# A change to a kernel

A Trainium2 kernel in raw Bass for eight cores. Each change is traced through the code before it is run; then its result is given, and at the end why.

## The inputs

From the reference program:

~~~python
D_MODEL = 2048
BATCH = 1
SEQ = 512
DEPTH = 2
DEC_BATCH = 8
DEC_SEQ = 4
PAST_LEN = 2048
PAGE_SIZE = 128
D_MIX = D_MODEL
HEAD_DIM = 64
D_ATT = D_MIX // 2
N_HEADS = D_ATT // HEAD_DIM
N_KV_HEADS = 4
GROUP = N_HEADS // N_KV_HEADS
D_KV = N_KV_HEADS * HEAD_DIM
WINDOW = 128
ROPE_THETA = 10000.0
D_POOL = D_MIX // 4
POOL_WINDOWS = (2, 4, 8, 16)
N_POOL_GROUPS = len(POOL_WINDOWS)
POOL_GROUP_DIM = D_POOL // N_POOL_GROUPS
POOL_HIST = max(POOL_WINDOWS) - 1
D_SGU = D_MIX - D_ATT - D_POOL
CHUNK = 128
N_SGU_HEADS = 4
SGU_HEAD_DIM = D_SGU // N_SGU_HEADS
SPLIT_SIZES = (D_ATT, D_KV, D_KV, D_ATT, D_POOL, D_POOL, D_SGU, D_SGU, D_SGU)
D_IN = sum(SPLIT_SIZES)
EPS = 1e-6
kernel_name = "hymba_swa_pool_sgu_step"
_drawn_inputs = setup_inputs
def setup_inputs(seed: int = 0) -> dict:
    key = jax.random.key(seed)
    ks = jax.random.split(key, 16)
    nrm = jax.random.normal
    win = min(WINDOW, PAST_LEN)
    return {
        "x_prompt": nrm(ks[0], (BATCH, SEQ, D_MODEL), jnp.float32),
        "x_sample": nrm(ks[1], (DEC_BATCH, DEC_SEQ, D_MODEL), jnp.float32),
        "cache_k": nrm(ks[2], (DEPTH, DEC_BATCH, win, N_KV_HEADS, HEAD_DIM), jnp.float32),
        "cache_v": nrm(ks[3], (DEPTH, DEC_BATCH, win, N_KV_HEADS, HEAD_DIM), jnp.float32),
        "state_pool": nrm(ks[4], (DEPTH, DEC_BATCH, POOL_HIST, D_POOL), jnp.float32),
        "w_in": nrm(ks[5], (DEPTH, D_MODEL, D_IN), jnp.float32) * D_MODEL ** -0.5,
        "w_out": nrm(ks[6], (DEPTH, D_MIX, D_MODEL), jnp.float32) * D_MIX ** -0.5,
        "norm_pre": 1.0 + 0.1 * nrm(ks[7], (DEPTH, D_MODEL), jnp.float32),
        "norm_post": 1.0 + 0.1 * nrm(ks[8], (DEPTH, D_MODEL), jnp.float32),
        "attn_sinks": 0.5 * nrm(ks[9], (DEPTH, N_HEADS), jnp.float32),
        "pool_w": nrm(ks[10], (DEPTH, N_POOL_GROUPS, POOL_GROUP_DIM, POOL_GROUP_DIM), jnp.float32) * POOL_GROUP_DIM ** -0.5,
        "pool_scale": 1.0 + 0.1 * nrm(ks[11], (DEPTH, D_POOL), jnp.float32),
        "sgu_ln_g": 1.0 + 0.1 * nrm(ks[12], (DEPTH, D_SGU), jnp.float32),
        "sgu_ln_b": 0.02 * nrm(ks[13], (DEPTH, D_SGU), jnp.float32),
        "sgu_w": nrm(ks[14], (DEPTH, N_SGU_HEADS, CHUNK, CHUNK), jnp.float32) * CHUNK ** -0.5,
        "sgu_b": 1.0 + 0.1 * nrm(ks[15], (DEPTH, N_SGU_HEADS, CHUNK), jnp.float32),
    }
def setup_inputs(seed=0):
    import zlib
    import numpy as np
    out = dict(_drawn_inputs(seed))
    spreads = {}
    factors = {'attn_sinks': 6.083, 'sgu_ln_b': 2.77}
    for name, (base, spread) in spreads.items():
        noise = np.random.default_rng([zlib.crc32(name.encode()), seed]).standard_normal(out[name].shape)
        drawn = base * np.exp(spread * noise) if base else spread * noise
        out[name] = __import__('jax').numpy.asarray(drawn.astype(out[name].dtype))
    for name, factor in factors.items():
        out[name] = (out[name] * factor).astype(out[name].dtype)
    return out
~~~

## The kernel

This version passes the check below. Parts that the changes do not touch are left out, as marked.

~~~python
from contextlib import ExitStack
import numpy as np
import concourse.bass as bass
from concourse import mybir
F32 = mybir.dt.float32
F32R = mybir.dt.float32r
ALU = mybir.AluOpType
ACT = mybir.ActivationFunctionType
AX_X = mybir.AxisListType.X
P = 128
CORES = 8
D = 2048
KT = D // P
DEPTH = 2
SEQ = 512
CB = SEQ // CORES
WIN = 128
HB = WIN // CB
DT = 4
# ... lines 20 to 30 left out
NCOL = SMP + DT
F = (WIN, 2 * WIN)
SLOTS = (HB + 1, 1)
JG = (0, HB)
NF = tuple(NCOL - f for f in F)
NFMAX = NF[0]
KEYS = WIN + CB
PADH = HIST + 1
EXT = tuple(PADH + s * CB + PADH + DT for s in SLOTS)
VS_LEAD, XB_LEAD = CB, PADH
NB = 56
KV0, VS0, Q0, XB0, U0, GB0, GC0, GA0, OUT0 = 0, 4, 8, 16, 20, 24, 28, 32, 40
COL = {VS0: 4096, Q0: 0, XB0: 2560, U0: 3584, GB0: 3072, GC0: 4608, GA0: 1536}
KV_COLS = (1280, 1408, 1024, 1152)
OUT_ORDER = list(range(8, 16)) + list(range(0, 8))
HK = KT // 2
RAW1, RAW2 = 5, 10
HS = (3, 5)
LEAD = (1, 2)
NZ = 4
A0, S0, PM0 = (16, 20), (16, 22), (24, 26)
# ... lines 52 to 65 stand in the diff
    return (n - Q0) // 4
def done_at(l, n):
    if not grouped(l, n):
        return n
    return n - n % 4 + 4 if GA0 <= n < OUT0 else n + 4
def unit_at(l, m, after):
    u, rest = divmod(m - after[l] - A0[l], UNIT_EVERY[l])
    return u if rest == 0 and 0 <= u < UNITS[l] else None
EVAC, GATE, GATED, MIXS = ([{} for _ in range(DEPTH)] for _ in range(4))
for _l in range(DEPTH):
    for _n in range(VS0, NB):
        if _n < OUT0 or not grouped(_l, _n):
            EVAC[_l].setdefault(done_at(_l, _n), []).append(_n)
        if GB0 <= _n < OUT0:
            _g = max(done_at(_l, _n) + 2 - _l, SILU_AT[_l] + (_n - GB0) // 2 if _n < GC0 else 0)
            GATE[_l].setdefault(max(done_at(_l, _n) + 1, SILU_AT[_l]), []).append(_n)
            GATED[_l].setdefault(min(_g, OUT0 + _l), []).append(_n)
            MIXS[_l].setdefault(min(_g + 1, OUT0 + _l), []).append(_n - GB0)
STEPS = [done_at(l, NB - 4) + 4 - 3 * l for l in range(DEPTH)]
SPLITS = [(l, n, hf) for l in range(DEPTH) for n in range(NB) for hf in range(2) if l == 0 or grouped(l, n)]
# ... lines 86 to 91 left out
HALVES = [(l, n, hf) for l in range(DEPTH) for n in range(VS0, NB) for hf in range(2)
          if (2 * (n % 4) + hf < 7 if grouped(l, n) else hf == 0)]
def side_plan(l):
    plan = {}
    def at(n, k, key):
        plan.setdefault((n, k), []).append(key)
    s = SLOTS[l]
    a0, s0 = A0[l], S0[l]
    at(*((VS0, 2), (KV0, 12))[l], ("xsum", 0))
    for i in range((s + HB + 1) // 2):
        at(VS0 + 1, 1, ("vt", i))
    for j in range(s):
        at(9 + j, 13, ("ln", j))
    at(12, 13, ("lns", 0))
    for u in range(UNITS[l]):
        at(a0 + u * UNIT_EVERY[l], -1, ("sc", u))
        at(a0 + u * UNIT_EVERY[l] + TURN_AT[l], 8 if u else 13, ("tp", u))
# ... lines 109 to 116 stand in the diff
        at(done_at(l, GC0 + h), 4, ("sg", h))
    if l < DEPTH - 1:
        at(NB - 1, KT, ("ysum", 0))
    else:
        for q in range(4):
            at(14 + 2 * q, 8, ("xt", q))
    return plan
def first_col(l, n):
    if n < VS0:
        return F[l] - WIN
    if VS0 <= n < Q0:
        return F[l] - VS_LEAD
    if XB0 <= n < U0:
# ... lines 130 to 133 left out
def duals(n):
    return sum(dual(0, i) for i in range(n + 1))
LANDS, BEFORE = {}, {}
_last, _uses = {}, {}
for _l in range(DEPTH):
    for _m in range(2 * NB):
        _slot = _m % (RAW1, RAW2)[_l]
        _at = (_l,) + divmod(_m, 2)
        LANDS[_at], BEFORE[_at] = (_slot, _uses.get(_slot, 0) + 1), _last.get(_slot)
        _last[_slot], _uses[_slot] = _at, _uses.get(_slot, 0) + 1
def side_bank(l, kind, i):
    return {"sc": i % 2, "vt": i, "tp": 2, "ss": (3 * i, i)[l], "spt": 2, "spv": 3, "pm": (i + 1 - l) % 2, "sg": i % 2}.get(kind, 3)
PLANS = [side_plan(l) for l in range(DEPTH)]
SIDE = {}
_turn = [0] * 4
for _l in range(DEPTH):
    for _n, _k in sorted(PLANS[_l]):
        for _key in PLANS[_l][(_n, _k)]:
            _b = side_bank(_l, *_key)
            SIDE[(_l,) + _key] = (_b, _turn[_b])
            _turn[_b] += 1
def program(nc, xt, w_units, cos_t, sin_t, mask_t, smask_t, inv_t, wmask_t, tri_t, ident_t, g_pre_t, g_post_t, g_row,
            kc, vc, kc_rows, vc_rows, state_t, sink_t, ssink_t, pool_w, pscale_t, ln_g, ln_b, wt_t, wts_t, bs_t,
            y_out, k_out, v_out, pool_out, vn_out, nk_s, nv_s):
    with ExitStack() as ctx:
# ... lines 159 to 164 left out
        mix = sb("mix", [P, KT, NFMAX])
        w = [sb(f"w{j}", [P, HK, P])[:, :, :] for j in range(RAW1)]
# ... lines 167 to 169 left out
        h = sb("h", [P, KT, NFMAX])
        with ExitStack() as groups:
            h2 = groups.enter_context(nc.sbuf_tensor("h2", [P, KT, 2, XB_LEAD + NF[1]], F32R))
        x_tok = h[0:NF[1], :, :].rearrange("p t n -> p (t n)")[:, 0:D]
        g_tok = sb("g_tok", [P, 2 * KT * (XB_LEAD + NF[1])])[0:NF[1], 0:D]
        for parts, n in ((w_hi, "w_hi"), (w_lo, "w_lo")):
            parts += [sb(f"{n}{j}", [P, HK, P], F32R) for j in range(HS[0], HS[1])]
        sb("layer1_rest", [P, 2 * KT * NCOL - KT * NFMAX - 2 * KT * (XB_LEAD + NF[1]) - 2 * (HS[1] - HS[0]) * HK * P])
        cos, sin, rms, acc = (sb(n, [P, NCOL]) for n in ("cos", "sin", "rms", "acc"))
        turn_t = sb("turn", [P, 2, NCOL])
        cosr, sinr = turn_t[:, 0, :], turn_t[:, 1, :]
        mask = sb("mask", [P, SLOTS[0], KEYS])
        smask = sb("smask", [NH, WIN + DT])
        inv = sb("inv", [P, 4, NFMAX])
        wmask = sb("wmask", [P, SLOTS[0], CB])
# ... lines 185 to 188 left out
        kct = sb("kct", [P, 2, WIN + DT])
# ... lines 190 to 193 left out
        wt, wts = sb("wt", [P, 4, SLOTS[0], CB]), sb("wts", [DT, 4, DT])
        bs = sb("bs", [P, 4, NFMAX])
        vz, krot = sb("vz", [P, 2, NCOL]), sb("krot", [P, 2, NCOL])
# ... lines 197 to 217 left out
        with ExitStack() as second:
            zt = second.enter_context(nc.sbuf_tensor("zt", [P, 4 * P], F32))
# ... lines 220 to 227 left out
        y_tok = [v_tok[0:NF[1], 2 * q:2 * q + 2, :].rearrange("p e n -> p (e n)") for q in range(3)] + [zt[0:NF[1], :]]
        y_junk = sq[0:NF[1], :, :].rearrange("p e n -> p (e n)")[:, 0:4 * P]
        y_sums, y_inv = sb("y_sums", [P, 4]), sb("y_inv", [P, 3])
        Z = [ctx.enter_context(nc.psum_tensor(f"z{j}", [P, 512], F32)) for j in range(NZ)]
        B = [ctx.enter_context(nc.psum_tensor(f"side{j}", [P, 512], F32)) for j in range(4)]
        x_in = [sem(f"x_in{q}") for q in range(len(XCHUNKS) - 1)]
        w_first, hi_first, lo_first = sem("w_first"), sem("hi_first"), sem("lo_first")
        w_landed = [sem(f"w_landed{j}") for j in range(RAW2)]
        tab_in, rot_in, ident_in, g_in, att_in, mix_in, out_done, y_done = (sem(n) for n in (
            "tab_in", "rot_in", "ident_in", "g_in", "att_in", "mix_in", "out_done", "y_done"))
        set_up, kv_used, half_used, z_ready, z_free, evac_done = (sem(n) for n in (
            "set_up", "kv_used", "half_used", "z_ready", "z_free", "evac_done"))
# ... lines 240 to 242 left out
        w_hi_ready, w_split, h_hi_ready, mix_hi_ready, mix_ready = (sem(n) for n in (
            "w_hi_ready", "w_split", "h_hi_ready", "mix_hi_ready", "mix_ready"))
        h_ready, sq_ready, acc_done, x_sum_done = sem("h_ready"), sem("sq_ready"), sem("acc_done"), sem("x_sum_done")
        yg_ready, upd_ready, x_ready, x_ready_v = sem("yg_ready"), sem("upd_ready"), sem("x_ready"), sem("x_ready_v")
        y_squared, y_total, y_rms, y_inv_ready, g_tok_in = (sem(n) for n in ("y_squared", "y_total", "y_rms", "y_inv_ready", "g_tok_in"))
        side_full = [sem(f"side_full{j}") for j in range(4)]
        side_free = [sem(f"side_free{j}") for j in range(4)]
        kv_raw, k_ready, kct_ready = sem("kv_raw"), sem("k_ready"), sem("kct_ready")
        max_ready, exp_ready, den_ready, norm_ready = (sem(n) for n in ("max_ready", "exp_ready", "den_ready", "norm_ready"))
        smax_ready, sexp_ready, sprob_ready = sem("smax_ready"), sem("sexp_ready"), sem("sprob_ready")
        wt_ready, pooled_ready = sem("wt_ready"), sem("pooled_ready")
        var_ready, std_ready, vn_ready = sem("var_ready"), sem("std_ready"), sem("vn_ready")
        silu_ready, gate_done = sem("silu_ready"), sem("gate_done")
# ... lines 256 to 267 left out
        class Sides:
# ... lines 269 to 272 left out
            def wait_free(self, *key):
                b, turn = SIDE[(self.l,) + key]
                if turn:
                    self.eng.wait_ge(side_free[b], turn)
            def wait_full(self, *key):
                b, turn = SIDE[(self.l,) + key]
                self.eng.wait_ge(side_full[b], turn + 1)
            def wait_read(self, *key):
                b, turn = SIDE[(self.l,) + key]
                self.eng.wait_ge(side_free[b], turn + 1)
            def filled(self, ins, *key):
                ins.then_inc(side_full[SIDE[(self.l,) + key][0]], 1)
            def freed(self, ins, *key):
                ins.then_inc(side_free[SIDE[(self.l,) + key][0]], 1)
        def gate_slot(l, n):
            return zr[:, n % GATES, 0:NF[l]]
        def gate_tile(n):
            return n - GA0 if n >= GA0 else n - GB0 + 8
        def evacuated(eng, l, n):
            if n in (2, 3):
                eng.wait_ge(k_ready, l * 2 + n - 1)
            else:
                eng.wait_ge(evac_done, l * (NB - 2) + (n + 1 if n < 2 else n - 1))
        def projected(eng, l, n):
            eng.wait_ge(z_ready, l * NB + (n - n % 4 + 4 if grouped(l, n) else n + 1))
# ... lines 298 to 304 left out
        def used(eng, l, n, hf):
            if n < VS0 and 2 * n + hf < 2 * VS0 - 1:
                eng.wait_ge(kv_used, l * (2 * VS0 - 1) + 2 * n + hf + 1)
            elif n < VS0:
                eng.wait_ge(z_ready, l * NB + VS0)
            elif (l, n, hf) in HALVES:
                eng.wait_ge(half_used, HALVES.index((l, n, hf)) + 1)
            elif grouped(l, n):
                eng.wait_ge(group_done, group(n) + 1)
            else:
                eng.wait_ge(z_ready, l * NB + n + 1)
        def low_ready(eng, at):
            eng.wait_ge(w_split, SPLITS.index(at) + 1)
        def mixed(l, i, part):
            if l:
                return mix2[:, i, part, :]
            if i < HK:
                return hs[:, 2 * i:2 * i + 2, part, 0:NFMAX // 2]
            return mix_late[:, i - HK, part, :]
        def mixer(l, i):
            t = mixes[l][:, OUT_ORDER[i], 0:NF[l]]
            return t.rearrange("p (a n) -> p a n", a=2) if l == 0 and i < HK else t
        def group_bank(n):
            return Z[group(n) % 2] if n < OUT0 else Z[group(n) - group(OUT0)]
# ... lines 329 to 331 left out
        def x_square(t):
            return sq_flat[:, t % 3 * NF[0]:(t % 3 + 1) * NF[0]]
        def y_at(n):
            return mix[:, n, 0:NF[0]]
        @block.sync
        def _(sp):
            def load_tables():
                for dst, src in ((mask[:, :, :], mask_t), (smask[:, :], smask_t), (wmask[:, :, :], wmask_t), (tri[:, :], tri_t),
                                 (inv[:, :, :].rearrange("p g n -> p (g n)"), inv_t.rearrange("g n -> (g n)").partition_broadcast(P)),
                                 (g_post[:, :], g_post_t)):
                    sp.dma_start(dst, src).then_inc(tab_in, 16)
            def load_turn():
                sp.dma_start(cos[:, :], cos_t).then_inc(rot_in, 16)
                sp.dma_start(sin[:, :], sin_t).then_inc(rot_in, 16)
                sp.dma_start(ident[:, :], ident_t).then_inc(ident_in, 16)
            def load_attention(l):
                for dst, src in ((kct[:, :, 0:WIN], kc[l]), (cv[:, :], vc[l]), (sink[:, :, :], sink_t[l]), (ssink[:, :], ssink_t[l])):
                    sp.dma_start(dst, src).then_inc(att_in, 16)
            def load_pooling(l):
                c0 = EXT[l] - DT - HIST
                for dst, src in ((ext[l][:, :, c0:c0 + HIST], state_t[l]),
# ... lines 353 to 364 stand in the diff
                slot, _ = LANDS[(l, n, hf)]
                before = BEFORE[(l, n, hf)]
                if before in SPLITS:
                    low_ready(sp, before)
                elif before:
                    used(sp, *before)
                elif slot >= RAW2 - 2:
                    sp.wait_ge(x_ready, KT)
                src = w_units[l, n, :, hf * HK * P:(hf + 1) * HK * P].rearrange("p (t c) -> p t c", c=P)
                if (l, n, hf) == (0, 0, 0):
# ... lines 375 to 400 stand in the diff
                        load_attention(0)
                    if l == 0 and n == VS0 + 2:
                        load_pooling(0)
                        load_spatial(0)
# ... lines 405 to 423 stand in the diff
                            sp.dma_start(g_tok[r0:r1, :], g_row.partition_broadcast(r1 - r0)).then_inc(g_tok_in, 16)
                    for hf in range(2):
                        m = 2 * n + hf
                        c = m + (m > 0)
# ... lines 428 to 439 stand in the diff
            for l in range(DEPTH):
                side = Sides(pe, l)
                s, f, nf, ub = SLOTS[l], F[l], NF[l], UBASE[l]
                kv0 = f - WIN
                def turn(out, src):
                    return pe.transpose(out, src, ident[0:src.shape[0], 0:src.shape[0]])
                def keep_warm(count):
                    for _ in range(count):
                        pe.matmul(B[2][:, 0:CB], ones[:, :], ones[:, 0:CB], start=True, stop=True)
                def xsum(_):
                    if l == 0:
                        pe.wait_ge(acc_done, KT - 1)
# ... lines 452 to 454 left out
                def x_turn(q):
                    pe.wait_ge(x_ready, (DEPTH - 1) * KT)
                    for j in range(4):
                        mm = turn(side.bank("xt", q)[0:nf, j * P:(j + 1) * P], x[:, 4 * q + j, f:NCOL])
                    return mm
                def ysum(_):
                    pe.wait_ge(acc_done, (l + 1) * ADDS)
                    pe.matmul(side.bank("ysum", 0)[:, 0:nf], ones[:, :], acc[:, 0:nf], start=True, stop=False)
# ... lines 463 to 465 left out
                    return pe.matmul(side.bank("ysum", 0)[:, 0:nf], ones[:, :], sq[:, (KT - 1) % 2, 0:nf], start=False, stop=True)
                def v_turn(i):
# ... lines 468 to 471 left out
                    for e in (2 * i, 2 * i + 1):
# ... lines 473 to 479 left out
                        for t in range(2):
                            mm = turn(o[0:size, (e % 2) * 256 + t * P:(e % 2) * 256 + (t + 1) * P], vz[:, t, c0:c0 + size])
                    return mm
                def scores(u):
                    g, j = divmod(u, s)
# ... lines 485 to 487 left out
                    for hp in range(2):
                        mm = pe.matmul(side.bank("sc", u)[:, hp * KEYS:(hp + 1) * KEYS],
                                       q_rot[p0:p0 + HD, g // 2, j, 2 * hp:2 * hp + 2, :].rearrange("p e q -> p (e q)"),
                                       krot[p0:p0 + HD, g // 2, kv0 + j * CB:kv0 + j * CB + KEYS], start=True, stop=True)
                    return mm
                def turn_probs(u):
                    pe.wait_ge(norm_ready, ub + u + 1)
                    o = side.bank("tp", u)
                    for hp in range(2):
                        turn(o[:, hp * P:(hp + 1) * P], prob[:, u % 2, hp, 0:P])
                        mm = turn(o[0:CB, 256 + hp * P:256 + (hp + 1) * P], prob[:, u % 2, hp, P:KEYS])
                    return mm
                def values(u):
                    g, j = divmod(u, s)
# ... lines 502 to 507 left out
                def sample_scores(i):
                    evacuated(pe, l, XB0 - 1)
                    pe.wait_ge(att_in, 16 * NATT * (l + 1))
                    pe.wait_ge(kct_ready, l + 1)
                    for t in range(2):
                        mm = pe.matmul(side.bank("ss", i)[0:NH, t * (WIN + DT):(t + 1) * (WIN + DT)],
                                       q_smp[i * HD:(i + 1) * HD, t, :, :].rearrange("p e t -> p (e t)"), kct[i * HD:(i + 1) * HD, t, :], start=True, stop=True)
                    return mm
                def sample_turn(_):
                    pe.wait_ge(sprob_ready, l + 1)
                    o = side.bank("spt", 0)
# ... lines 519 to 522 left out
                def sample_values(_):
                    side.wait_read("spt", 0)
# ... lines 525 to 531 left out
                def pool_mix(g):
                    pe.wait_ge(pooled_ready, l * 4 + g + 1)
                    pe.wait_ge(mix_in, 16 * NMIX * (l + 1))
# ... lines 535 to 544 left out
                def spatial(hh):
                    pe.wait_ge(vn_ready, sum(SLOTS[:l + 1]) + l + 1)
# ... lines 547 to 553 left out
                def side_jobs(n, k):
                    for key in PLANS[l].get((n, k), ()):
                        side.wait_free(*key)
# ... lines 557 to 584 left out
                def group_turn(q):
# ... lines 586 to 589 left out
                    for j in range(4):
                        turn(turned(n + j), zt[0:c, j * P:(j + 1) * P]).then_inc(z_ready, 1)
# ... lines 592 to 667 left out
        def _(act):
# ... lines 669 to 671 left out
            def split(l, n, hf):
                if (l, n, hf) not in SPLITS:
                    return
                slot, use = LANDS[(l, n, hf)]
                c = 0
                if (l, n, hf) == (0, 0, 0):
                    act.wait_ge(w_first, 16)
                    c = VS0
                    act.activation(w_hi[0][:, 0:c, :], w[slot][:, 0:c, :], ACT.Copy).then_inc(hi_first, 1)
                act.wait_ge(w_landed[slot], 16 * use)
                if SHARER[(l, n, hf)]:
                    used(act, *SHARER[(l, n, hf)])
                act.activation(w_hi[WHERE[(l, n, hf)]][:, c:HK, :], w[slot][:, c:HK, :], ACT.Copy).then_inc(w_hi_ready, 1)
# ... lines 685 to 691 left out
            def split_mixer(l, i):
                act.wait_ge(gate_done, l * KT + i + 1)
                act.activation(mixed(l, i, 0), mixer(l, i), ACT.Copy).then_inc(mix_hi_ready, 1)
            for l in range(DEPTH):
                side = Sides(act, l)
                s, f, nf, ub = SLOTS[l], F[l], NF[l], UBASE[l]
                kv0 = f - WIN
                def root(key, dst, src):
                    side.wait_full(key, 0)
# ... lines 701 to 706 left out
                def exps(u):
                    act.wait_ge(max_ready, ub + u + 1)
# ... lines 709 to 717 left out
                def swap_query(n):
                    act.wait_ge(z_free, duals(n))
                    for q in range(4):
                        a, b = q * 32, (q ^ 1) * 32
                        act.activation(zz[a:a + 32, 1, 0:nf], zz[b:b + 32, 0, 0:nf], ACT.Copy).then_inc(q_swapped, 1)
                def swap_key(t):
# ... lines 724 to 726 left out
                    for q in range(4):
                        a, b = q * 32, (q ^ 1) * 32
                        act.activation(ksw[a:a + 32, t, kv0:NCOL], krot[b:b + 32, t, kv0:NCOL], ACT.Copy).then_inc(k_swapped, 1)
                def attended(u):
                    g, j = divmod(u, s)
# ... lines 732 to 753 left out
                def sample_probs_out():
                    side.wait_full("spt", 0)
                    o = side.bank("spt", 0)
                    act.activation(pst[:, 0, :], o[:, 0:NKV * NH], ACT.Copy)
                    side.freed(act.activation(pst[0:DT, 1, :], o[0:DT, NKV * NH:2 * NKV * NH], ACT.Copy), "spt", 0)
                def sample_attended():
                    side.wait_full("spv", 0)
                    for e in range(2):
                        o = side.bank("spv", 0)[0:HD, 0:NKV * NH].rearrange("p (i e t) -> p i e t", e=2, t=DT)[:, :, e, :]
                        ins = act.activation(mixes[l][e * HD:(e + 1) * HD, 0:8, nf - DT:nf], o, ACT.Copy)
                    side.freed(ins, "spv", 0)
# ... lines 765 to 767 left out
                for t in range(KT):
                    gain = g_pre[:, l * KT + t:l * KT + t + 1]
                    if l == 0:
                        if t == 0:
                            act.wait_ge(g_in, 16)
                        if t in XCHUNKS:
                            act.wait_ge(x_in[XCHUNKS.index(t)], 16)
                        act.activation(hs[:, t, 0, :], x[:, t, :], ACT.Copy, scale=gain).then_inc(h_hi_ready, 1)
                        if t in SPLIT_AFTER:
                            split(0, *divmod(SPLIT_AFTER.index(t), 2))
                        if t >= 3:
                            act.wait_ge(acc_done, t - 2)
                        act.activation((acc if t == 0 else sq[:, t % 2, :])[:, kv0:NCOL], x[:, t, kv0:NCOL], ACT.Square).then_inc(sq_ready, 1)
                    else:
                        act.wait_ge(x_ready, (l - 1) * KT + t + 1)
                        act.activation(h[:, t, :], x[:, t, kv0:NCOL], ACT.Copy, scale=gain).then_inc(h_ready, 1)
                        if t >= 4:
# ... lines 785 to 801 stand in the diff
                    act.activation(dst, Z[n][:, 0:NCOL - kv0], ACT.Copy).then_inc(kv_raw, 1)
                    if l == 0 and n == 1:
                        split(l, VS0 + 1, 0)
                if l == 0:
                    root("xsum", rms[:, kv0:NCOL], side.bank("xsum", 0)[:, kv0:NCOL])
                for m in range(VS0, STEPS[l]):
                    if l and m % 4 == 0 and Q0 < m <= OUT0:
                        q = group(m) - 1
                        act.wait_ge(group_done, q + 1)
                        if q:
                            act.wait_ge(z_ready, l * NB + Q0 + 4 * q)
                        c = NCOL - first_col(l, Q0 + 4 * q)
                        act.activation(zt[0:c, :], Z[q % 2][0:c, :], ACT.Copy).then_inc(zt_ready, 1)
                    if l and m % 4 == 0 and m > OUT0:
                        q = m // 4 - 1 - OUT0 // 4
                        act.wait_ge(group_done, group(m))
                        if q:
                            act.wait_ge(y_squared, q)
                        act.activation(y_junk, group_bank(m - 4)[0:nf, :], ACT.Square, accum_out=y_sums[0:nf, q:q + 1]).then_inc(y_squared, 1)
                    if l == 0 and m > VS0:
                        split(l, m + LEAD[l], 0)
                    if l == 0 and Q0 < m <= XB0:
# ... lines 824 to 838 left out
                    if l:
                        split(l, m + LEAD[l], 0)
                    if l or m != OUT0:
                        split(l, m + LEAD[l], 1)
# ... lines 843 to 851 left out
                    if m == VS0 + 3:
                        evacuated(act, l, 3)
                        act.activation(kct[:, :, WIN:WIN + DT], krot[:, :, SMP:NCOL], ACT.Copy).then_inc(kct_ready, 1)
                    g = m - PM0[l]
                    if 0 <= g < 4:
                        act.wait_ge(mix_in, 16 * NMIX * (l + 1))
                        side.wait_full("pm", g)
                        side.freed(act.activation(mixes[l][:, 8 + g, 0:nf], side.bank("pm", g)[:, 0:nf], ACT.Copy, scale=pscale[:, g:g + 1]), "pm", g)
                    q = (m - 15) / 2
                    if l == DEPTH - 1 and q in range(4):
                        q = int(q)
                        side.wait_full("xt", q)
                        side.freed(act.activation(x_tok[:, q * 4 * P:(q + 1) * 4 * P], side.bank("xt", q)[0:nf, :], ACT.Copy), "xt", q)
# ... lines 865 to 888 left out
                    for n in [n for n in EVAC[l].get(m, ()) if n >= OUT0]:
# ... lines 890 to 893 left out
                        act.activation(acc[:, 0:nf] if i == 0 else sq[:, i % 2, 0:nf], y_at(i), ACT.Square).then_inc(sq_ready, 1)
                if l < DEPTH - 1:
                    root("ysum", rms[:, 0:nf], side.bank("ysum", 0)[:, 0:nf])
                else:
                    act.wait_ge(y_total, 1)
                    act.activation(y_inv[0:nf, 1:2], y_inv[0:nf, 0:1], ACT.Sqrt, bias=eps[0:nf, 0:1], scale=1.0 / D).then_inc(y_rms, 1)
                    act.wait_ge(y_inv_ready, 1)
                    act.wait_ge(yg_ready, 3)
                    act.activation(y_tok[2], y_tok[2], ACT.Copy, scale=y_inv[0:nf, 2:3]).then_inc(y_scaled, 1)
        @block.vector
        def _(dve):
            own = Own(dve, own_v)
            def split(l, n, hf):
                at = (l, n, hf)
                if at in SPLITS:
                    c = 0
                    if at == (0, 0, 0):
                        c = VS0
                        dve.wait_ge(hi_first, 1)
                        dve.tensor_tensor(w_lo[0][:, 0:c, :], w[LANDS[at][0]][:, 0:c, :], w_hi[0][:, 0:c, :].bitcast(F32), ALU.subtract).then_inc(lo_first, 1)
                    dve.wait_ge(w_hi_ready, SPLITS.index(at) + 1)
                    dve.tensor_tensor(w_lo[WHERE[at]][:, c:HK, :], w[LANDS[at][0]][:, c:HK, :], w_hi[WHERE[at]][:, c:HK, :].bitcast(F32), ALU.subtract
                                      ).then_inc(w_split, 1)
# ... lines 917 to 919 left out
            def normalise_y(t):
                dve.scalar_tensor_tensor(y_at(t), y_at(t), g_post[:, t:t + 1], rpost[:, 0:NF[0]], ALU.mult, ALU.mult).then_inc(upd_ready, 1)
            for l in range(DEPTH):
                side = Sides(dve, l)
                s, f, nf, ub = SLOTS[l], F[l], NF[l], UBASE[l]
                kv0 = f - WIN
                ln_rows = [(j, P) for j in range(s)] + [(3, DT)]
                def evacuate(n):
# ... lines 928 to 934 left out
                    if l or n:
                        dve.wait_ge(evac_done, l * (NB - 2) + (n if n < 2 else n - 2))
                    if dual(l, n):
                        dve.wait_ge(lo_ready, duals(n))
                        apart(dve)
                        dst = zz[:, 0, 0:nc_]
                        dve.tensor_tensor(dst, zl[:, n % 2, 0:nc_], z, ALU.add).then_inc(z_free, 1)
# ... lines 942 to 982 left out
                def turn_key(t):
# ... lines 984 to 988 left out
                    dve.tensor_tensor(krot[:, t, c], krot[:, t, c], ksw[:, t, c], ALU.subtract).then_inc(k_ready, 1)
                def windows(g):
                    if g == 0:
                        dve.wait_ge(set_up, 2 + DEPTH)
                    dve.wait_ge(mix_in, 16 * NMIX * (l + 1))
# ... lines 994 to 997 left out
                    src, shift = a, 1
                    for i in range(g + 1):
                        dst = (win_a, win_b)[i % 2]
                        own.mark(dve.tensor_tensor(dst[:, 2 * shift - 1:e], src[:, 2 * shift - 1:e], src[:, shift - 1:e - shift], ALU.add))
                        own.settle()
                        src, shift = dst, 2 * shift
# ... lines 1004 to 1009 left out
                def mask_weights(hh):
                    dve.wait_ge(mix_in, 16 * NMIX * (l + 1))
                    j = slice(JG[l], JG[l] + s)
                    dve.tensor_tensor(wt[:, hh, j, :], wt[:, hh, j, :], wmask[:, j, :], ALU.mult).then_inc(wt_ready, 1)
                    if hh == 3:
                        dve.tensor_tensor(wts[:, :, :], wts[:, :, :], tri[:, :].unsqueeze(1).broadcast_to((DT, 4, DT)), ALU.mult).then_inc(wt_ready, 1)
                def add_square(phase, i, c0, c1):
# ... lines 1017 to 1019 left out
                    dve.tensor_tensor(acc[:, c0:c1], acc[:, c0:c1], sq[:, i % 2, c0:c1], ALU.add).then_inc(acc_done, 1)
                def maxima(u):
# ... lines 1022 to 1025 left out
                    for hp in range(2):
                        ins = dve.tensor_tensor_reduce(prob[:, u % 2, hp, :], side.bank("sc", u)[:, hp * KEYS:(hp + 1) * KEYS], mask[:, JG[l] + j, :],
                                                       1.0, NEG, ALU.add, ALU.max, c[:, 0, hp:hp + 1])
                    side.freed(ins, "sc", u)
                    side.wait_read("sc", u)
                    own.mark(dve.scalar_tensor_tensor(c[:, 2, :], c[:, 0, :], -SCALE, sink[:, g, :], ALU.mult, ALU.min))
                    own.settle()
                    dve.tensor_tensor(c[:, 3, :], c[:, 2, :], sink[:, g, :], ALU.subtract).then_inc(max_ready, 1)
                def denominators(u):
                    c = sm[:, u % 2, :, :]
                    dve.wait_ge(exp_ready, ub + u + 1)
                    own.mark(dve.tensor_tensor(c[:, 1, :], c[:, 4, :], es[:, u % 2, :], ALU.add))
                    own.settle()
                    dve.reciprocal(c[:, 5, :], c[:, 1, :]).then_inc(den_ready, 1)
                def sample_read():
                    for i in range(2):
                        side.wait_full("ss", i)
                        side.freed(dve.tensor_tensor(ps[:, i:NKV:2, :],
                                                     side.bank("ss", i)[0:NH, 0:2 * (WIN + DT)].rearrange("p (e k) -> p e k", e=2),
                                                     smask[:, :].unsqueeze(1).broadcast_to((NH, 2, WIN + DT)), ALU.add), "ss", i)
                def sample_maxima():
# ... lines 1047 to 1049 left out
                    own.mark(dve.tensor_reduce(sms[:, 0, :], ps[:, :, :], AX_X, ALU.max))
                    own.settle()
                    own.mark(dve.scalar_tensor_tensor(sms[:, 2, :], sms[:, 0, :], -SCALE, ssink[:, :], ALU.mult, ALU.min))
                    own.settle()
                    dve.tensor_tensor(sms[:, 3, :], sms[:, 2, :], ssink[:, :], ALU.subtract).then_inc(smax_ready, 1)
                def sample_probs():
                    dve.wait_ge(sexp_ready, l + 1)
                    own.mark(dve.tensor_tensor(sms[:, 1, :], sms[:, 4, :], ess[:, :], ALU.add))
# ... lines 1058 to 1060 left out
                    dve.tensor_tensor(ps[:, :, :], ps[:, :, :], sms[:, 5, :].unsqueeze(2).broadcast_to((NH, NKV, WIN + DT)),
                                      ALU.mult).then_inc(sprob_ready, 1)
                def gate(n):
                    o, a = mixes[l][:, gate_tile(n), 0:nf], gate_slot(l, n)
                    dve.wait_ge(silu_ready, l * KT + n - GB0 + 1)
                    if n < GC0:
                        side.wait_read("pm", n - GB0)
                    elif n == GA0:
                        side.wait_read("pv", UNITS[l] - 1)
                        side.wait_read("spv", 0)
                    apart(dve)
                    if GC0 <= n < GA0:
                        hh = n - GC0
                        side.wait_read("sg", hh)
                        apart(dve)
                        own.mark(dve.tensor_tensor(o, o, sgt[:, hh % 2, 0:nf], ALU.mult))
                        own.settle()
                    dve.tensor_tensor(o, o, a, ALU.mult).then_inc(gate_done, 1)
                if l == 0:
                    for t in range(KT):
# ... lines 1081 to 1083 left out
                        dve.scalar_tensor_tensor(hs[:, t, 1, :], x[:, t, :], g_pre[:, t:t + 1], hs[:, t, 0, :].bitcast(F32), ALU.mult,
                                                 ALU.subtract).then_inc(h_ready, 1)
                        if t in SPLIT_AFTER:
                            split(0, *divmod(SPLIT_AFTER.index(t), 2))
# ... lines 1088 to 1090 left out
                    for m in range(len(SPLIT_AFTER), 2 * VS0 + 3):
                        split(l, *divmod(m, 2))
                    dve.wait_ge(rot_in, 32)
                else:
                    for step in range(KT + 3):
                        if step < KT:
                            normalise_y(step)
                        t = step - 1
                        if 0 <= t < KT:
                            dve.wait_ge(upd_ready, t + 1)
                            xs = x[:, t, F[0]:NCOL]
                            dve.tensor_tensor(xs, xs, y_at(t), ALU.add).then_inc(x_ready, 1)
                        t = step - 3
                        if t >= 1:
                            dve.wait_ge(sq_ready, 2 * KT + t + 1)
                            if t > 1:
# ... lines 1107 to 1113 stand in the diff
                if l:
                    evacuated(dve, l - 1, 3)
                own.mark(dve.tensor_tensor(cosr[:, kv0:NCOL], cos[:, kv0:NCOL], rms[:, kv0:NCOL], ALU.mult))
                own.mark(dve.tensor_tensor(sinr[:, kv0:NCOL], sin[:, kv0:NCOL], rms[:, kv0:NCOL], ALU.mult))
                own.settle()
                if l:
                    for t in range(0, KT, 4):
                        dve.wait_ge(h2_hi_ready, t // 4 + 1)
                        dve.tensor_tensor(h2[:, t:t + 4, 1, :], h[:, t:t + 4, WIN - XB_LEAD:], h2[:, t:t + 4, 0, :].bitcast(F32),
                                          ALU.subtract).then_inc(h2_ready, 1)
                if l == 0:
                    split(l, VS0 + 1, 1)
                for n in range(2):
                    evacuate(n)
                dve.wait_ge(att_in, 16 * NATT * (l + 1))
                if l == 0:
                    dve.wait_ge(tab_in, 16 * NTAB)
                own.mark(dve.tensor_scalar(sink[:, :, :], sink[:, :, :], -1.0, None, ALU.mult))
                own.mark(dve.tensor_scalar(ssink[:, :], ssink[:, :], -1.0, None, ALU.mult))
                for m in range(VS0, STEPS[l]):
# ... lines 1134 to 1136 left out
                    if l == 0 and m > VS0:
                        split(l, m + LEAD[l], 0)
                    if l == 0 and Q0 < m <= XB0:
# ... lines 1140 to 1149 left out
                    if l:
                        split(l, m + LEAD[l], 0)
# ... lines 1152 to 1174 left out
                    if r in range(len(ln_rows)):
                        j, p = ln_rows[int(r)]
                        dve.wait_ge(mix_in, 16 * NMIX * (l + 1))
# ... lines 1178 to 1180 left out
                        own.mark(dve.scalar_tensor_tensor(v, v, mv[0:p, j, 0:1], lnp[0:p, 0, :], ALU.subtract, ALU.mult))
                        own.settle()
                        dve.scalar_tensor_tensor(v, v, rstd[0:p, j:j + 1], lnp[0:p, 1, :], ALU.mult, ALU.add).then_inc(vn_ready, 1)
                    if l or m > VS0 and m != OUT0:
                        split(l, m + LEAD[l], 1)
# ... lines 1186 to 1196 left out
                    if l == 0 and m == OUT0:
                        split(l, m + LEAD[l], 1)
                    for n in EVAC[l].get(m, ()):
                        if GC0 <= n < GA0:
                            hh = n - GC0
                            side.wait_full("sg", hh)
                            side.freed(dve.tensor_tensor(sgt[:, hh % 2, 0:nf], side.bank("sg", hh)[:, 0:nf], bs[:, hh, NFMAX - nf:NFMAX], ALU.add),
                                       "sg", hh)
                        if n < OUT0:
                            evacuate(n)
                            continue
                        dve.wait_ge(z_ready, n + 1)
                        dve.wait_ge(lo_ready, duals(n))
                        dve.tensor_tensor(y_at(n - OUT0), zl[:, n % 2, 0:nf], Z[n % NZ][:, 0:nf], ALU.add).then_inc(evac_done, 1)
                        if 1 <= n - OUT0 < KT - 1:
# ... lines 1212 to 1222 stand in the diff
                    side.wait_read("ysum", 0)
                    own.mark(dve.reciprocal(rpost[:, 0:nf], rms[:, 0:nf]))
                    own.settle()
            nf = NF[-1]
            dve.wait_ge(y_rms, 1)
            dve.reciprocal(y_inv[0:nf, 2:3], y_inv[0:nf, 1:2]).then_inc(y_inv_ready, 1)
            dve.wait_ge(y_inv_ready, 1)
            dve.wait_ge(yg_ready, 4)
            apart(dve)
            for q in (3, 0, 1):
                xs = x_tok[:, q * 4 * P:(q + 1) * 4 * P]
                dve.scalar_tensor_tensor(xs, y_tok[q], y_inv[0:nf, 2:3], xs, ALU.mult, ALU.add).then_inc(x_ready_v, 1)
            xs = x_tok[:, 2 * 4 * P:3 * 4 * P]
            dve.wait_ge(y_scaled, 1)
            dve.tensor_tensor(xs, xs, y_tok[2], ALU.add).then_inc(x_ready_v, 1)
        @block.gpsimd
        def _(pool):
            pool.memset(ones[:, :], 1.0 / D).then_inc(set_up, 1)
            pool.memset(eps[:, :], EPS).then_inc(set_up, 1)
            for l in range(DEPTH):
                pool.memset(ext[l][:, :, PADH + SLOTS[l] * CB:PADH + SLOTS[l] * CB + 1], 0.0).then_inc(set_up, 1)
def tables(c):
# ... lines 1245 to 1251 left out
    j = np.arange(SLOTS[0])[None, :, None]
    diff = q + WIN - k
    mask = np.where((diff >= 0) & (diff < WIN) & (CB * (c - NPRE + j) + k >= 0), 0.0, NEG)
    t, kk = (np.arange(NH) % DT)[:, None], np.arange(WIN + DT)[None, :]
    smask = np.where((kk > t) & (kk - WIN <= t), 0.0, NEG)
    full = np.maximum(pos[F[0]:], 0)
    inv = np.stack([1.0 / np.minimum(w, full + 1.0) for w in POOLW])
    src, dst = r[:, None, None], np.arange(CB)[None, None, :]
    odd = ((c - HB + np.arange(SLOTS[0])) % 2 == 1)[None, :, None]
    wmask = np.where(src < CB, odd, src - CB <= dst)
# ... lines 1262 to 1265 left out
def lay_out(c, a):
# ... lines 1267 to 1271 left out
    half = (c - HB + np.arange(SLOTS[0])) % 2
    w = a["sgu_w"].transpose(0, 3, 1, 2)
    wt = np.stack([np.concatenate([w[:, 0:CB, :, hf * CB:(hf + 1) * CB], w[:, hf * CB:(hf + 1) * CB, :, hf * CB:(hf + 1) * CB]], 1)
                   for hf in half], 3)
    bs = np.concatenate([a["sgu_b"][:, :, hf * CB:(hf + 1) * CB] for hf in half] + [a["sgu_b"][:, :, 0:DT]], 2)
    sinks = a["attn_sinks"].reshape(DEPTH, NKV, 2, 2)
    return {
        "xt": xc.T.reshape(KT, P, NCOL).transpose(1, 0, 2),
        "kc": a["cache_k"][:, c].reshape(DEPTH, WIN, 2, P).transpose(0, 3, 2, 1),
        "vc": a["cache_v"][:, c].reshape(DEPTH, WIN, NKV * HD),
        "kc_rows": a["cache_k"][:, c].reshape(DEPTH, WIN, NKV * HD),
        "vc_rows": a["cache_v"][:, c].reshape(DEPTH, WIN, NKV * HD),
# ... lines 1284 to 1286 left out
        "wt": wt, "wts": w[:, 0:DT, :, 0:DT], "bs": bs,
# ... lines 1288 to 1338 left out
~~~

## The check

Each version is built for the chip and then run in the instruction-level simulator with its race detector on. The run must end, and the outputs must be finite and agree with the reference within bounds. A version can fail by a data race, a semaphore race, a deadlock, NaN or inf, wrong values, a read of memory that it has not written, or a refusal by the build. The simulator fills memory that was never written with NaN and refuses most reads of bytes that still belong to an earlier tile. The race detector takes semaphore waits and drains, with what follows from them, as order. Queue order serves between TensorE's matmuls and transposes, except in the row-tile case below; on another engine it does not order a compute instruction's write after an earlier compute instruction's read, whatever the distance. It also counts as data races, when nothing orders them, two engines on one PSUM bank and 32-partition quadrant, reads included; two matmuls from different row tiles of one tiling mode into one bank and quadrant; and two Pool instructions in which different Q7 cores both read or both write the same 16 partitions, the cores being counted from each operand's start partition. A wait on an engine's compute instruction covers its earlier compute instructions. Most reads of SBUF or PSUM bytes last written under another tensor's name are refused, padding included.

## Change 1, to the kernel above

~~~diff
--- before.py
+++ after.py
@@ -52,14 +52,15 @@
 WIN_AT, MASK_AT, BN_AT, STD_AT, LN_AT = ((19, 1), (21, 2)), 7, (16, 12), (20, 15), ((23, 1), (25, 2))
 UNIT_EVERY, EXP_AT, DEN_AT, TURN_AT, VALUE_AT, OUT_AT = (1, 2), (0, 1), (0, 2), (1, 3), (2, 5), (2, 6)
 GATES = 4
+GAIN_AT = (OUT0 + 6, OUT0 + 10, OUT0 + 14, NB)
 SILU_AT = (OUT0 - 12, 0)
 UNITS = tuple(NKV * s for s in SLOTS)
 UBASE = (0, UNITS[0])
-XCHUNKS = (0, 1, 2, 4, 8, 12, KT)
-SPLIT_AFTER = (0, 3, 7, 11, 13, 15)
+XCHUNKS = (0, 1, 2, 4, 6, 8, 10, 12, 14, KT)
+SPLIT_AFTER = (0, 1, 3, 5, 7, 9, 11, 13)
 WARM = (12, 5, 16)
 ADDS = 2 * KT - 3
-NTAB, NATT, NMIX, OUTS = 6, 4, 8, 6
+NTAB, NATT, NMIX, OUTS = 6, 4, 8, (8, 4)
 def grouped(l, n):
     return l == DEPTH - 1 and n >= Q0
 def group(n):
@@ -109,8 +110,8 @@
         at(a0 + u * UNIT_EVERY[l] + VALUE_AT[l], 4, ("pv", u))
     at(s0, 15, ("ss", 0))
     at(s0, 15, ("ss", 1))
-    at(s0 + 5, 13, ("spt", 0))
-    at(s0 + 6, 13, ("spv", 0))
+    at(s0 + 6, 2, ("spt", 0))
+    at(s0 + 7, 2, ("spv", 0))
     for g in range(4):
         at(PM0[l] + g, 2, ("pm", g))
     for h in range(4):
@@ -353,12 +354,14 @@
                                  (poolw[:, :, :], pool_w[l].rearrange("g c d -> c g d")), (pscale[:, :], pscale_t[l])):
                     sp.dma_start(dst, src).then_inc(mix_in, 16)
             def load_spatial(l):
-                for dst, src in ((wt[:, :, :, :], wt_t[l]), (wts[:, :, :], wts_t[l])):
+                j = slice(JG[l], JG[l] + SLOTS[l])
+                for dst, src in ((wt[:, :, j, :], wt_t[l][:, :, j, :]), (wts[:, :, :], wts_t[l])):
                     sp.dma_start(dst, src).then_inc(mix_in, 16)
             def load_norm(l, i):
                 sp.dma_start(lnp[:, i, :], (ln_g, ln_b)[i][l].partition_broadcast(P)).then_inc(mix_in, 16)
             def load_bias(l):
-                sp.dma_start(bs[:, :, :].rearrange("p h n -> p (h n)"), bs_t[l].rearrange("h n -> (h n)").partition_broadcast(P)).then_inc(mix_in, 16)
+                c = slice(NFMAX - NF[l], NFMAX)
+                sp.dma_start(bs[:, :, c], bs_t[l][:, c].partition_broadcast(P)).then_inc(mix_in, 16)
             def load_x(t0, t1, q):
                 sp.dma_start(x[:, t0:t1, :], xt[:, t0:t1, :]).then_inc(x_in[q], 16)
             def load_half(l, n, hf):
@@ -375,26 +378,28 @@
                     sp.dma_start(w[slot][:, 0:VS0, :], src[:, 0:VS0, :]).then_inc(w_first, 16)
                     load_x(XCHUNKS[1], XCHUNKS[2], 1)
                     sp.dma_start(w[slot][:, VS0:HK, :], src[:, VS0:HK, :]).then_inc(w_landed[slot], 16)
+                    sp.wait_ge(w_first, 16)
                     return
                 sp.dma_start(w[slot], src).then_inc(w_landed[slot], 16)
             def write_keys(l):
                 evacuated(sp, l, 1)
                 evacuated(sp, l, 3)
-                for dst, src in ((v_out[l], vz[:, :, NCOL - DT - WIN:NCOL]), (k_out[l], krot[:, :, NCOL - DT - WIN:NCOL]),
-                                 (nk_s[l], kc_rows[l, DT:WIN]), (nv_s[l], vc_rows[l, DT:WIN])):
+                for dst, src in ((v_out[l], vz[:, :, NCOL - DT - WIN:NCOL]), (k_out[l], krot[:, :, NCOL - DT - WIN:NCOL])):
                     sp.dma_start(dst, src).then_inc(out_done, 16)
+            def write_cache(l):
+                for dst, src in ((nk_s[l], kc_rows[l, DT:WIN]), (nv_s[l], vc_rows[l, DT:WIN])):
+                    sp.dma_start(dst, src).then_inc(out_done, 16)
+            def values_read(key):
+                b, turn = SIDE[(0,) + key]
+                sp.wait_ge(side_free[b], turn + 1)
             def write_rows(l):
                 evacuated(sp, l, U0 - 1)
                 sp.wait_ge(vn_ready, sum(SLOTS[:l + 1]) + l + 1)
                 sp.dma_start(pool_out[l], ext[l][:, :, EXT[l] - DT - PADH - HIST:EXT[l]]).then_inc(out_done, 16)
                 sp.dma_start(vn_out[l], vn[0:DT, 3, :]).then_inc(out_done, 16)
             for l in range(DEPTH):
-                late = ((RAW1, RAW2)[l] + 1) // 2
+                late = (RAW1 + 1) // 2
                 for n in range(NB):
-                    if n == VS0 + 6 + late:
-                        write_keys(l)
-                    if n == GB0 + 4 + late:
-                        write_rows(l)
                     if l == 0 and n == VS0:
                         load_turn()
                         load_tables()
@@ -405,19 +410,27 @@
                         load_norm(0, 0)
                         load_norm(0, 1)
                         load_bias(0)
-                    if l == 0 and n == OUT0 + 3:
-                        sp.wait_ge(gate_done, GC0 - GB0)
+                    if l == 0 and n == VS0 + 6 + late:
+                        write_keys(0)
+                    if l == 0 and XB0 + 1 <= n <= XB0 + DEPTH:
+                        write_cache(n - XB0 - 1)
+                    if l == 0 and n == GB0 + 4 + late:
+                        write_rows(0)
+                    if l == 0 and n == GA0 - 1:
+                        values_read(("spv", 0))
+                        sp.wait_ge(max_ready, UNITS[0])
+                        load_attention(1)
+                    if l == 0 and n == GA0:
+                        values_read(("pm", 3))
                         load_pooling(1)
-                    if l == 0 and n == OUT0 + 4:
-                        sp.wait_ge(gate_done, GA0 - GB0)
+                    if l == 0 and GA0 + 1 <= n <= GA0 + 2:
+                        sp.wait_ge(vn_ready, SLOTS[0] + 1)
+                        load_norm(1, n - GA0 - 1)
+                    if l == 0 and n == GA0 + 4:
+                        values_read(("sg", 3))
                         load_spatial(1)
-                    if l == 0 and OUT0 + 5 <= n < OUT0 + 7:
-                        load_norm(1, n - OUT0 - 5)
-                    if l == 0 and n == OUT0 + 7:
+                    if l == 0 and n == GA0 + 5:
                         load_bias(1)
-                    if l == 0 and n == OUT0 + 8:
-                        sp.wait_ge(gate_done, GA0 - GB0 + 1)
-                        load_attention(1)
                     if l == DEPTH - 1 and n == OUT0 + 8:
                         sp.wait_ge(group_done, group(OUT0))
                         for r0, r1 in ((0, CB), (CB, NF[1])):
@@ -428,12 +441,14 @@
                         if l == 0 and c + 1 < len(XCHUNKS):
                             load_x(XCHUNKS[c], XCHUNKS[c + 1], c)
                         load_half(l, n, hf)
+            write_keys(DEPTH - 1)
+            write_rows(DEPTH - 1)
             for i, q in enumerate((3, 0, 1, 2)):
                 sp.wait_ge(x_ready_v, i + 1)
                 for r0, r1 in ((0, CB), (CB, NF[1])):
                     sp.dma_start(y_out[r0:r1, q * 4 * P:(q + 1) * 4 * P], x_tok[r0:r1, q * 4 * P:(q + 1) * 4 * P]).then_inc(y_done, 16)
             sp.wait_ge(y_done, 16 * 8)
-            sp.wait_ge(out_done, 16 * OUTS * DEPTH)
+            sp.wait_ge(out_done, 16 * sum(OUTS))
         @block.tensor
         def _(pe):
             pe.wait_ge(set_up, 2)
@@ -785,17 +800,14 @@
                             act.wait_ge(x_sum_done, t - 3)
                         act.activation(acc[:, kv0:NCOL] if t == 0 else x_square(t), x[:, t, kv0:NCOL], ACT.Square).then_inc(sq_ready, 1)
                 if l == 0:
-                    for m in range(len(SPLIT_AFTER), 2 * VS0 - 1):
-                        split(l, *divmod(m, 2))
-                if l == 0:
-                    for m in range(2 * VS0 - 1, 2 * VS0 + 2):
+                    for m in range(len(SPLIT_AFTER), 2 * VS0 + 2):
                         split(l, *divmod(m, 2))
                 else:
                     root("xsum", rms[:, kv0:NCOL], side.bank("xsum", 0)[:, kv0:NCOL])
                     act.wait_ge(h_ready, (l + 1) * KT)
                     for t in range(0, KT, 4):
                         act.activation(h2[:, t:t + 4, 0, :], h[:, t:t + 4, WIN - XB_LEAD:], ACT.Copy).then_inc(h2_hi_ready, 1)
-                    act.wait_ge(out_done, 16 * OUTS * l)
+                    act.wait_ge(out_done, 16 * OUTS[0] * l)
                 for n in range(VS0):
                     act.wait_ge(z_ready, l * NB + n + 1)
                     dst = vz[:, n, kv0:NCOL] if n < 2 else krot[:, n - 2, kv0:NCOL]
@@ -1107,7 +1119,7 @@
                                 dve.wait_ge(x_sum_done, t - 1)
                                 apart(dve)
                             dve.tensor_tensor(acc[:, kv0:NCOL], acc[:, kv0:NCOL], x_square(t), ALU.add).then_inc(x_sum_done, 1)
-                    dve.wait_ge(out_done, 16 * OUTS * l)
+                    dve.wait_ge(out_done, 16 * OUTS[0] * l)
                 side.wait_read("xsum", 0)
                 own.mark(dve.reciprocal(rms[:, kv0:NCOL], rms[:, kv0:NCOL]))
                 own.settle()
@@ -1212,11 +1224,14 @@
                             add_square(1, n - OUT0, 0, nf)
                     if l and m % 4 == 0 and m > OUT0:
                         q = m // 4 - 1 - OUT0 // 4
+                        if q == 3:
+                            dve.wait_ge(y_squared, q + 1)
+                            dve.tensor_reduce(y_inv[0:nf, 0:1], y_sums[0:nf, :], AX_X, ALU.add).then_inc(y_total, 1)
+                    if l and m in GAIN_AT:
+                        q = GAIN_AT.index(m)
                         dve.wait_ge(y_squared, q + 1)
                         dve.wait_ge(g_tok_in, 32)
-                        if q == 3:
-                            dve.tensor_reduce(y_inv[0:nf, 0:1], y_sums[0:nf, :], AX_X, ALU.add).then_inc(y_total, 1)
-                        dve.tensor_tensor(y_tok[q], group_bank(m - 4)[0:nf, :], g_tok[:, q * 4 * P:(q + 1) * 4 * P], ALU.mult).then_inc(yg_ready, 1)
+                        dve.tensor_tensor(y_tok[q], group_bank(OUT0 + 4 * q)[0:nf, :], g_tok[:, q * 4 * P:(q + 1) * 4 * P], ALU.mult).then_inc(yg_ready, 1)
                     if m == S0[l]:
                         sample_read()
                 if l < DEPTH - 1:
~~~

### Trace

**Step 1, hunks in order.**
- Constants: new `GAIN_AT`; `XCHUNKS` has 9 chunks (6 before); `SPLIT_AFTER` has 8 entries (6 before); `OUTS` becomes `(8, 4)`.
- `side_plan`: `spt` moves from s0+5, 13 to s0+6, 2, and `spv` from s0+6, 13 to s0+7, 2 (banks 2 and 3).
- Loads: `load_spatial` covers only slots `j`; `load_bias` covers only columns `c`, without the flattening.
- `load_half`: SP waits on `w_first`.
- SP: `write_keys` is divided, with `write_cache` and `values_read` new. Layer-1 tables load at n = 31 to 37. Layer-1 writes follow the loop.
- Final wait: `16 * sum(OUTS)`.
- ACT: two split loops merge; ACT and DVE wait for `16 * OUTS[0] * l`.
- DVE: the gain products move to `GAIN_AT`.

**Step 2, x chunks.** `x_in` has len − 1 = 9 semaphores. With `c = m + (m > 0)`, m=0 loads chunk 0, the first half loads chunk 1, m=1 loads chunk 2 (tiles 2, 3), m=4 chunk 5, and m=7 chunk 8 (tiles 14, 15). At m=8, c+1 = 10 is not below 10. Every chunk is loaded once. ACT waits at t in `XCHUNKS`; t=14 is index 8.

Can SP's slot waits block x? Chunk 8 follows the load of m=6, whose slot 1 held m=1; its split is now done at t=1. No cycle there.

**Step 3, earlier splits.** Does a split at tile t wait for a use that needs a later tile? Layer 0 has `HS[0]` = 3 high slots, so m=3, now after t=5, would wait for the use of m=0. If m=0 held tiles 0 to 7 of output 0, PE would need tiles 6 and 7, and ACT would be stuck.

The printed code points the other way. The first part of half 0 is `w[slot][:, 0:VS0, :]`, four blocks, one for each of the four KV outputs, ready with x tile 0; the old table split m=4 after t=13. A half in the KV phase is therefore two k-tiles by four outputs. `WHERE` and `SHARER` are left out. On that reading m=3 (t=5) waits for tiles 0, 1; m=4 (t=7) for 2, 3; m=7 (t=13) for 8, 9. All come earlier than the split.

The raw side also holds: m=5 (after t=9) loads after the split of m=0, and m=7 (after t=13) after that of m=2, done at t=3.

**Step 4, split counts.** ACT does 0 to 7 inside the tile loop, then `range(8, 10)`. DVE does 0 to 7, then `range(8, 11)`. Both keep SPLITS order, so `w_hi_ready` indices agree. DVE's split at t=1 waits for ACT's split at t=1, which precedes ACT's `acc_done` wait of that tile. SP's new wait on `w_first` depends on a DMA already issued.

**Step 5, moved side jobs.** Does a bank's turn order change? Layer 0: `tp` u is at (17+u, 8), so `spt` at (22,2) stands between tp4 (21,8) and tp5 (22,8), as at (21,13). `pv` u is at (18+u, 4), so `spv` at (23,2) stands between pv4 (22,4) and pv5 (23,4), as before. Layer 1: `spt` (28,2) stands between tp2 (27,8) and tp3 (29,8); `spv` (29,2) between pv1 (27,4) and pv2 (29,4). All turn numbers are unchanged.

ACT's call sites for the two reads are left out. In the part shown for layer 0, ACT splits the next block's halves inside its step, so PE can reach k=2 of the following block. The call sites cannot be closed further from the print.

**Step 6, early `load_attention(1)` at n=31.** It overwrites `kct[:, :, 0:WIN]`, `cv`, `sink` and `ssink`. The spv read by ACT follows PE's sample values, which follow `sprob_ready`, which follows `sample_maxima`; that covers kct, cv and ssink. `sink` is read in `maxima`, whose last instruction increments `max_ready`; 12 increments are all of `UNITS[0]`. ACT's kct write covers WIN onward, which is disjoint.

Deadlock? SP has issued blocks up to 30. The last maxima belong to step 27 and spv to block 23, so neither needs block 31. `att_in` was 64 before these increments, because DVE waited for it before the maxima.

**Step 7, the mix tables.**
- n=32: freeing pm 3 is ACT's read with `pscale`, after PE's reads of `poolw`. The state columns begin at PADH+65, beside the memset column PADH+64.
- n=33, 34: `vn_ready` ≥ 4 is three slots plus the sample row, all reads of `lnp`.
- n=36: sg 3 is freed by DVE after PE's last `wt` reads; that same DVE instruction reads `bs`, which closes n=37.
- Each wait falls at or before step 31, reachable with the blocks issued.
- Count: 3+2+2+1 = 8 = NMIX. Layer 0's 128 had arrived, since ACT's pm path waits for it.

**Step 8, partial loads.** For layer 1, `j` = slice(2,3); `mask_weights` uses the same `JG[l]` slice. `wt` in DRAM is [128,4,3,64], so both sides are [128,4,1,64]. Bias columns NFMAX−NF[l] to NFMAX equal what DVE reads, `bs[:, hh, NFMAX - nf:NFMAX]`; layer 0 keeps all columns. `bs_t[l][:, c].partition_broadcast(P)` gives P by 4 by nf, the destination's shape. The repetition is in the source, which the Trainium skill's DMA page allows.

**Step 9, outputs.** Layer 0 issues 2 (keys) + 2 + 2 (cache) + 2 (rows) = 8, so 128 is met only by all of them. That protects vz, krot and vn before layer 1 rewrites them. Layer 1's four come after the loop, behind layer-1 evacuations that follow the 128 wait. Total 12 = sum(OUTS).

Do later writes disturb the late reads? y_tok uses `v_tok` and `zt`, x_tok lies in `h`, y_junk in `sq`. `zt` was already rewritten at steps 20 to 40 while vn and ext were live. No overlap is visible.

**Step 10, gains.** STEPS[1] = 57, so m=56 runs. Gains fall at 46, 50, 54 and 56, each after `y_squared` q+1, so ACT's read of that bank is over. Output group q has its own bank Z[q], and PE's writes ended before ACT's square through `group_done`. `OUT0 + 4 * q` names the bank that `m - 4` named. The `yg_ready` order stays 0 to 3. At 56 the y_total reduction keeps its own y_squared wait. The g_tok DMA wait comes later than before, and each product has one PSUM input.

**Step 11, weighing.** No printed line yields a fault. The riskiest new access is the DMA into `sink`, closed by `sp.wait_ge(max_ready, UNITS[0])`, with the spv read for the rest. What remains is the hidden ACT order around spt/spv and the hidden half layout. The forecast is a pass.

Verdict before the run: it passes the check (chance of passing: 86 in 100).

### Result

The version passed the check. It also gave the right result on a Trainium2 chip.

## Why change 1 passed

A near version failed with a data race:

~~~text
RaceCondition: Single-core race (core 0)
READ(w2) without proper synchronization with prior op WRITE(w2) that updates w_landed2 to 48, but this READ only waited on w_landed2 >= 32. The prior op is SDMA packets on HWDGE queue of SP (qSPDynamicHW) engines 0,1,2,3,4,5,6,7,8,9,10,11,12,13,14,15 (#43 on engine 0).
Prior Instruction I-104 :  SP DMACopy wait:S[w_split]>=8 out=[dt.float32@w2_set:[[1024, 128], [1, 1024]]] in=[dt.float32@in_w_units_set+1572864:[[2048, 128], [1, 1024]]] queue=qSPDynamicHW mode=Copy oob_is_err=True cce_op=AluOpType.bypass single_packet=False ant_dge_precooked=True  update:S[w_landed2]+=16
[cut]
~~~

From that version to this one:

~~~diff
--- before.py
+++ after.py
@@ -801,8 +801,5 @@
                         act.activation(acc[:, kv0:NCOL] if t == 0 else x_square(t), x[:, t, kv0:NCOL], ACT.Square).then_inc(sq_ready, 1)
                 if l == 0:
-                    for m in range(len(SPLIT_AFTER), 2 * VS0 - 1):
-                        split(l, *divmod(m, 2))
-                if l == 0:
-                    for m in range(2 * VS0 - 1, 2 * VS0 + 2):
+                    for m in range(len(SPLIT_AFTER), 2 * VS0 + 2):
                         split(l, *divmod(m, 2))
                 else:
~~~

The change could most easily have broken where `SPLIT_AFTER` grows to 8 entries. ACT splits halves 0 to 7 inside the tile loop, so the rest must begin at 8: `for m in range(len(SPLIT_AFTER), 2 * VS0 + 2):` gives 8 and 9, each once. DVE's loop, `2 * VS0 + 3`, gives 8, 9 and 10.

The near version keeps two loops. The first, `range(8, 7)`, is empty; the second, `range(7, 10)`, splits half 7 again. Half 7 lies in slot 2 (7 mod 5) as its second use, so ACT's wait is `w_landed2 >= 32`. The message's write is SP's I-104: source offset 1572864 is 6 × 262144, so n = 6, half 12, the slot's third use, raising the count to 48. SP issues it after `w_split >= 8`, which the first split of half 7 satisfies. ACT's repeated read then has nothing ordering it against that DMA. The reader's id is cut; ACT's repeated `split` is likely, since it waits on `w_landed`.

In the kernel before the change, six entries made the ranges 6 and 7 to 9, disjoint. The rule is in the code: `BEFORE` lets a slot be reloaded after one split of each half. The message shows the check's side. The near version on a chip: not run.

The trace in hindsight. The forecast was right. Step 4 decided it: "`range(8, 10)`" on ACT and "`range(8, 11)`" on DVE, recounted with VS0 = 4, continue the tile loop's 0 to 7 without a repeat. It did not say that the second old loop would have repeated half 7, and step 11 ranked the `sink` load as riskiest instead.

On recount, no step's conclusion is false, but at least two details are. Step 4 names an `acc_done` wait of tile 1, and ACT has none before tile 3 (`if t >= 3`). Step 5 puts every layer-0 tp at k=8, and tp0 is at (17, 13) (`8 if u else 13`). Neither changes an order. Step 3 rests on a reading of the half layout, with `WHERE` and `SHARER` left out; step 5 on ACT and DVE call sites not printed; step 6 on the unprinted step of the last maxima. The pass settles these for the check, and the right result on the chip agrees.

To carry over. When a table that schedules the first items of a job grows, recount every loop that handles the rest: a start tied to another constant can process an item twice, after its buffer may already be reloaded.
